# A change to a kernel

A Trainium2 kernel in raw Bass. Each change is traced through the code before it is run; then its result is given, and at the end why.

## The inputs

From the reference program:

~~~python
D_MODEL = 1024
BATCH = 1
SEQ = 256
DEPTH = 1
HEAD_DIM = 64
MIX_WIDTH = D_MODEL
A_HEADS = (MIX_WIDTH // 2) // HEAD_DIM
A_KV_HEADS = 2
B_HEADS = (MIX_WIDTH - A_HEADS * HEAD_DIM) // HEAD_DIM
B_KV_HEADS = 2
A_W = A_HEADS * HEAD_DIM
A_KV_W = A_KV_HEADS * HEAD_DIM
B_W = B_HEADS * HEAD_DIM
B_KV_W = B_KV_HEADS * HEAD_DIM
IN_WIDTH = A_W + 2 * A_KV_W + B_W + 2 * B_KV_W
Q_BLOCK = 128
WINDOW = 128
GRID_W = 64
ROPE_THETA = 10000.0
REL_BUCKETS = 32
REL_MAX_DIST = 128
N_GROUPS = 4
EXPERTS_PER_GROUP = 8
TOP_K = 2
D_EXPERT = D_MODEL // 2
EPS = 1e-6
NEG_INF = -1e30
kernel_name = "hymba_axial_window_hmoe_encoder"
_drawn_inputs = setup_inputs
def setup_inputs(seed: int = 0) -> dict:
    key = jax.random.key(seed)
    ks = jax.random.split(key, 20)
    L, D, F = DEPTH, D_MODEL, D_EXPERT
    G, E = N_GROUPS, EXPERTS_PER_GROUP
    nrm = lambda k, shape, scale: jax.random.normal(k, shape, jnp.float32) * scale
    return {
        "x": nrm(ks[0], (BATCH, SEQ, D), 1.0),
        "norm1_g": 1.0 + nrm(ks[1], (L, D), 0.02),
        "w_in": nrm(ks[2], (L, D, IN_WIDTH), D ** -0.5),
        "qn_g": 1.0 + nrm(ks[3], (L, HEAD_DIM), 0.02),
        "kn_g": 1.0 + nrm(ks[4], (L, HEAD_DIM), 0.02),
        "sink": nrm(ks[5], (L, B_HEADS), 0.5),
        "rel_bias": nrm(ks[6], (REL_BUCKETS, B_HEADS), 0.5),
        "gnorm_a": 1.0 + nrm(ks[7], (L, A_W), 0.02),
        "gnorm_b": 1.0 + nrm(ks[8], (L, B_W), 0.02),
        "w_o": nrm(ks[9], (L, MIX_WIDTH, D), MIX_WIDTH ** -0.5),
        "norm2_g": 1.0 + nrm(ks[10], (L, D), 0.02),
        "w_group": nrm(ks[11], (L, D, G), D ** -0.5),
        "b_group": nrm(ks[12], (L, G), 0.01),
        "w_expert": nrm(ks[13], (L, D, G * E), D ** -0.5),
        "b_expert": nrm(ks[14], (L, G * E), 0.01),
        "w_gate": nrm(ks[15], (L, G, E, D, F), D ** -0.5),
        "w_up": nrm(ks[16], (L, G, E, D, F), D ** -0.5),
        "w_down": nrm(ks[17], (L, G, E, F, D), F ** -0.5),
        "final_g": 1.0 + nrm(ks[18], (D,), 0.02),
    }
def setup_inputs(seed=0):
    import zlib
    import numpy as np
    out = dict(_drawn_inputs(seed))
    spreads = {}
    factors = {'kn_g': 4.1,
     'sink': 8.0,
     'gnorm_a': 9.588,
     'gnorm_b': 10.763,
     'b_group': 26.473,
     'b_expert': 34.55,
     'final_g': 8.332,
     'norm2_g': 4.556}
    for name, (base, spread) in spreads.items():
        noise = np.random.default_rng([zlib.crc32(name.encode()), seed]).standard_normal(out[name].shape)
        drawn = base * np.exp(spread * noise) if base else spread * noise
        out[name] = __import__('jax').numpy.asarray(drawn.astype(out[name].dtype))
    for name, factor in factors.items():
        out[name] = (out[name] * factor).astype(out[name].dtype)
    return out
~~~

## The kernel

This version passes the check below. Parts that the changes do not touch are left out, as marked.

~~~python
from contextlib import ExitStack
import numpy as np
import concourse.bass as bass
from concourse import mybir
F32 = mybir.dt.float32
I32 = mybir.dt.int32
BF16 = mybir.dt.bfloat16
ALU = mybir.AluOpType
ACT = mybir.ActivationFunctionType
AX_X = mybir.AxisListType.X
P = 128
D = 1024
S = 256
TT = S // P
HD = 64
KC = D // P
IN_W = 1536
# ... lines 18 to 21 left out
EXPERTS = GROUPS * PER_GROUP
F = D // 2
FC = F // P
EPS = 1e-6
NEG = -1e30
# ... lines 27 to 34 stand in the diff
PAIR_UNITS = FIXED // 2 + SORTED_PAIRS
# ... lines 36 to 44 stand in the diff
C_ALL = C_E_COL + 1
def shape_constants():
    c = np.zeros((P, C_ALL), np.float32)
    c[:, C_ID:C_ID + P] = np.eye(P)
    c[:, C_UP:C_UP + P] = np.triu(np.ones((P, P)), 1)
    c[:, C_ONE:C_ONE + P] = 1.0
    c[:, C_IOTA:C_IOTA + CAP] = np.arange(1, CAP + 1)
    half = HD // 2
    inv = np.float32(10000.0) ** (-np.arange(0, half, 2, dtype=np.float32) / np.float32(half))
    row = np.repeat(np.arange(S // GRID_W), GRID_W).astype(np.float32)[:, None] * inv
# ... lines 55 to 62 stand in the diff
    c[:, C_TIE:C_TIE + EXPERTS] = tie
    c[0:EXPERTS, C_TIE_COL] = tie
    c[0:EXPERTS, C_E_COL] = e
    rel = 2 * P - 1 - np.arange(4 * P)
    n = np.abs(rel)
    nb = BUCKETS // 2
    far = nb // 2 + (np.log(np.maximum(n, 1).astype(np.float32) / np.float32(nb // 2))
# ... lines 70 to 76 stand in the diff
    shape[axis] = n
    return v.broadcast_to(shape)
# ... lines 79 to 94 stand in the diff
    w_in_c = w_in[0].rearrange("(c p) n -> c p n", p=P)
# ... lines 96 to 102 stand in the diff
        def sem(name):
            return ctx.enter_context(nc.semaphore(name))
        ring = sb("ring", RING * SLOT)
        h = sb("h", TT * D)[:].rearrange("p (t d) -> p t d", t=TT)
        region_x = sb("region_x", 2048)
# ... lines 108 to 138 stand in the diff
        o_junk = g2b[:, 768:1024].bitcast(BF16)
        xT = region_x[:].rearrange("p (c t) -> p c t", c=KC)
        o_sb = region_x[:].rearrange("p (t d) -> p t d", t=TT)
        hTr = region_x[:].rearrange("p (c t) -> p c t", c=KC)
        xgT = region_x[:, 0:1024].rearrange("p (c s) -> p c s", c=KC)
        y_slots = region_x[:, 1024:2048]
        qk = region_q[:].rearrange("p (t b d) -> p t b d", t=TT, b=20)
# ... lines 146 to 151 stand in the diff
        place_w = region_q[:, 2048:2304]
        qkT = region_t[:].rearrange("p (b t) -> p b t", b=10)
        hn = region_t[:, 0:2048].rearrange("p (t c k) -> p t c k", t=TT, c=KC)
        v_sb = region_v[:].rearrange("p (t h d) -> p t h d", t=TT, h=4)
        probs = region_p[:].rearrange("p (b l k) -> p b l k", b=2, l=4)
# ... lines 157 to 166 stand in the diff
        sink_b = sb("sink_b", 8)
        rank1 = sb("rank1", TT * EXPERTS)[:].rearrange("p (t e) -> p t e", t=TT)
        weight = sb("weight", TT * EXPERTS)[:].rearrange("p (t e) -> p t e", t=TT)
        weight_over = sb("weight_over", TT * 32)[:].rearrange("p (t e) -> p t e", t=TT)
        over_flag = sb("over_flag", 1, I32, 1)
        expert_at = sb("expert_at", EXPERTS, I32, 1)
        neg_half = stat[:, 0:16]
        ssx, rstd1, rstd1_8 = stat[:, 16:18], stat[:, 18:20], stat[:, 20:22]
        ssq = [stat[:, 24 + 8 * t:32 + 8 * t] for t in range(TT)]
        rq = [stat[:, 40 + 8 * t:48 + 8 * t] for t in range(TT)]
        ssk = stat[:, 56:60].rearrange("p (t h) -> p t h", t=TT)
        rk = stat[:, 60:64].rearrange("p (t h) -> p t h", t=TT)
        neg_max = stat[:, 64:96].rearrange("p (s l) -> p s l", s=8)
        row_max = stat[:, 96:128].rearrange("p (s l) -> p s l", s=8)
        sink_arg = stat[:, 128:144].rearrange("p (s l) -> p s l", s=4)
        sink_exp = stat[:, 144:160].rearrange("p (s l) -> p s l", s=4)
        denom = stat[:, 160:192].rearrange("p (s l) -> p s l", s=8)
        sso = stat[:, 192:196].rearrange("p (g t) -> p g t", g=2)
        ro = stat[:, 196:200].rearrange("p (g t) -> p g t", g=2)
        ss2, rstd2 = stat[:, 200:202], stat[:, 202:204]
        ssf, rstdf = stat[:, 204:208], stat[:, 208:210]
        HALVES = [(t, slice(512 * half, 512 * half + 512)) for t in range(TT) for half in range(2)]
# ... lines 189 to 195 stand in the diff
        g_off = scratch(TT * 4).rearrange("p (t n) -> p t n", t=TT)
        g_exp = scratch(TT * 4).rearrange("p (t n) -> p t n", t=TT)
        g_hot = scratch(TT * 4).rearrange("p (t n) -> p t n", t=TT)
        el_masked = scratch(TT * 32)
        el, first_e, hot1, hot2, w8, eq8 = (scratch(TT * 8).rearrange("p (t n) -> p t n", t=TT) for _ in range(6))
        chosen = scratch(TT * 32).rearrange("p (t e) -> p t e", t=TT)
        over_max = scratch(1)
        wide_e, wide_hot = scratch(1), scratch(EXPERTS)
# ... lines 204 to 218 stand in the diff
        gains_turned, line_ready, line_cut, line_masked = map(sem, ("gains_turned", "line_ready", "line_cut", "line_masked"))
        x_turned, xT_ready, ssx_ready, rstd1_ready = map(sem, ("x_turned", "xT_ready", "ssx_ready", "rstd1_ready"))
        qkv_done, qkv_cut, rope_tables, squared, ssq_ready, rq_ready, roped, k_roped = map(sem, ("qkv_done", "qkv_cut", "rope_tables", "squared", "ssq_ready", "rq_ready", "roped", "k_roped"))
        qk_turned, qkT_ready, scored, max_ready, sink_ready, probs_ready, sink_done = map(sem, ("qk_turned", "qkT_ready", "scored", "max_ready", "sink_ready", "probs_ready", "sink_done"))
        probs_turned, probsT_dve, probsT_act, weighted_v, o_ready = map(sem, ("probs_turned", "probsT_dve", "probsT_act", "weighted_v", "o_ready"))
        sso_ready, ro_ready, mix_turned, mixT_ready, projected, h_added = map(sem, ("sso_ready", "ro_ready", "mix_turned", "mixT_ready", "projected", "h_added"))
        ss2_ready, rstd2_ready, hn_ready, h_turned, hTr_act, hTr_dve, routed, gexp_ready, e2_ready, router_ready = map(
            sem, ("ss2_ready", "rstd2_ready", "hn_ready", "h_turned", "hTr_act", "hTr_dve", "routed", "gexp_ready", "e2_ready", "router_ready"))
        gexp_asked, e2_asked, chosen_ready, ranked, flag_ready = map(sem, ("gexp_asked", "e2_asked", "chosen_ready", "ranked", "flag_ready"))
        k_squared, ssk_ready, hg_ready = map(sem, ("k_squared", "ssk_ready", "hg_ready"))
        dve_chain, pool_chain = sem("dve_chain"), sem("pool_chain")
        pick_ready, gathered, picks_turned, xg_act, xg_dve = map(sem, ("pick_ready", "gathered", "picks_turned", "xg_act", "xg_dve"))
        gate_done, up_done, silu_done, act_done, act_turned, hT_ready = map(sem, ("gate_done", "up_done", "silu_done", "act_done", "act_turned", "hT_ready"))
        down_done, y_ready, place_ready, scattered, sc_free = map(sem, ("down_done", "y_ready", "place_ready", "scattered", "sc_free"))
# ... lines 233 to 238 stand in the diff
        STEPS = [(g, jg, qt) for g in (1, 0) for qt in range(TT) for jg in range(2)]
        block = ctx.enter_context(nc.Block())
        @block.sync
        def _(sp):
# ... lines 243 to 248 stand in the diff
            sp.dma_start(gain_rows[16:24, :], norm2_g.rearrange("l (c p) -> (l c) p", p=P)).then_inc(gain_in, 16)
            for c in range(KC):
                if c == 3:
                    sp.wait_ge(line_stored, 16)
# ... lines 253 to 270 stand in the diff
            for a in range(2):
# ... lines 272 to 315 stand in the diff
                sp.wait_ge(down_done, 2 * UNITS)
                with sp.Fori(0, EXPERTS) as e:
# ... lines 318 to 325 stand in the diff
                sp.dma_start(out_t[t][:, cols], final_out[:, t, cols]).then_inc(stored, 16)
            sp.wait_ge(stored, 16 * len(HALVES))
        @block.gpsimd
        def _(pool):
# ... lines 330 to 334 left out
            def rstd(dst, src, width, cols, ready):
                link(pool.tensor_scalar(dst, src, 1.0 / width, EPS, ALU.mult, ALU.add))
                pool.tensor_tensor(dst, dst, neg_half[:, 0:cols], ALU.pow).then_inc(ready, 1)
# ... lines 338 to 342 left out
            pool.wait_ge(ssx_ready, 2)
            link(pool.tensor_scalar(rstd1, ssx, 1.0 / D, EPS, ALU.mult, ALU.add))
# ... lines 345 to 351 stand in the diff
            pool.tensor_copy(sv[:, :, 0, :], gv[:, :, 1, :])
            link(pool.tensor_copy(sv[:, :, 1, :], gv[:, :, 0, :]))
            for a in range(2):
                pool.tensor_tensor(rope_c[:, a], cos, bcast(gains[:, a, :], 1, TT), ALU.mult)
                last = pool.tensor_tensor(rope_s[:, a], sin, bcast(gswap[:, a, :], 1, TT), ALU.mult)
# ... lines 357 to 362 left out
            link(pool.tensor_scalar(rk, ssk, 1.0 / HD, EPS, ALU.mult, ALU.add))
# ... lines 364 to 374 left out
            pool.tensor_tensor(k2, k2, bcast(rk, 3, HD), ALU.mult).then_inc(k_roped, 1)
            for t in range(TT):
# ... lines 377 to 381 left out
                rstd(rq[t], ssq[t], HD, 8, rq_ready)
            for k, (g, t) in enumerate(((1, 0), (1, 1), (0, 0), (0, 1))):
                pool.wait_ge(sso_ready, k + 1)
                rstd(ro[:, g, t:t + 1], sso[:, g, t:t + 1], D // 2, 1, ro_ready)
            pool.wait_ge(g2_in, 16)
            pool.wait_ge(scored, 8)
            for t in range(TT):
                pool.wait_ge(ss2_ready, t + 1)
                rstd(rstd2[:, t:t + 1], ss2[:, t:t + 1], D, 1, rstd2_ready)
                pool.tensor_tensor(hn[:, t].rearrange("p c k -> p k c"), h[:, t, :].rearrange("p (k c) -> p k c", c=KC),
                                   g2b[:].rearrange("p (k c) -> p k c", c=KC), ALU.mult).then_inc(hg_ready, 1)
            for t in range(TT):
                pool.wait_ge(ssf_ready, 2 * t + 2)
# ... lines 395 to 397 left out
        def _(act):
            act.dma_start(onehot_sb, onehot).then_inc(onehot_in, 16)
# ... lines 400 to 403 left out
            act.dma_start(router_b[:, 0:4], b_group[0].partition_broadcast(P)).then_inc(router_in, 16)
            act.dma_start(router_b[:, 4:36], b_expert[0].partition_broadcast(P)).then_inc(router_in, 16)
# ... lines 406 to 408 left out
            act.activation(junk, h[:, 0, :], ACT.Square, accum_out=ssx[:, 0:1]).then_inc(ssx_ready, 1)
# ... lines 410 to 413 left out
            act.activation(junk, h[:, 1, :], ACT.Square, accum_out=ssx[:, 1:2]).then_inc(ssx_ready, 1)
# ... lines 415 to 418 left out
            def cut(t, n, bank):
# ... lines 420 to 426 left out
                else:
                    b0, scale = (10, r8) if n == QB else (0, r1)
                    dst = qk[:, t, b0:b0 + 8, :].rearrange("p (j g) d -> p g j d", g=2)
# ... lines 430 to 439 left out
            def exps(s):
                g, jg, qt = STEPS[s]
                act.wait_ge(max_ready, s + 1)
                for l in range(4):
                    if g:
                        src = probs[:, s % 2, l, :]
                    else:
                        src = ps[2 * (s % 2) + l // 2][:, (l % 2) * 256:(l % 2) * 256 + 256]
# ... lines 448 to 454 left out
            def cut_probs(s):
                act.wait_ge(probs_turned, 2 * s + 2)
                if s >= 2:
                    act.wait_ge(weighted_v, s - 1)
                act.activation(probsT[:, s % 2, 1], ps[5][:].rearrange("p (l q) -> p l q", l=4), ACT.Copy).then_inc(probsT_act, 1)
            def square_o(g, t, k):
# ... lines 461 to 464 left out
                act.activation(o_junk, w, ACT.Square, accum_out=sso[:, g, t:t + 1]).then_inc(sso_ready, 1)
            for s in range(8):
# ... lines 467 to 477 left out
                if s == 4:
                    act.dma_start(router_w[:, :, 0:4], w_group[0].rearrange("(c p) n -> p c n", p=P)).then_inc(router_w_in, 16)
                    act.dma_start(router_w[:, :, 4:36], w_expert[0].rearrange("(c p) n -> p c n", p=P)).then_inc(router_w_in, 16)
# ... lines 481 to 487 left out
            act.dma_start(g2b[:], norm2_g[0].partition_broadcast(P)).then_inc(g2_in, 16)
            act.wait_ge(h_added, 6)
            act.activation(h_junk, h[:, 0, :], ACT.Square, accum_out=ss2[:, 0:1]).then_inc(ss2_ready, 1)
# ... lines 491 to 496 left out
            act.activation(h_junk, h[:, 1, :], ACT.Square, accum_out=ss2[:, 1:2]).then_inc(ss2_ready, 1)
# ... lines 498 to 500 left out
                act.activation(hn[:, t], hn[:, t], ACT.Copy, scale=rstd2[:, t:t + 1]).then_inc(hn_ready, 1)
            act.wait_ge(gexp_asked, 1)
# ... lines 503 to 509 stand in the diff
                act.activation(xgT[:, 0:4, :], ps[GD0][:].rearrange("p (c s) -> p c s", c=4), ACT.Copy).then_inc(xg_act, 1)
            def silu(i):
# ... lines 512 to 515 left out
            def down_out(i):
                act.wait_ge(scattered, 4 * i + 4)
                for half in range(2):
                    act.wait_ge(down_done, 2 * i + 1 + half)
                    act.activation(y_slots[:, 512 * half:512 * half + 512], ps[GD0 + half][:], ACT.Copy).then_inc(y_ready, 1)
            gathered_out(0)
            act.wait_ge(ranks_turned, 1)
            act.activation(ranks_T[0:EXPERTS, :], ps[SC0][0:EXPERTS, :], ACT.Copy).then_inc(ranks_cut, 1)
            silu(0)
            for i in range(1, UNITS):
                gathered_out(i)
# ... lines 527 to 530 left out
            over = act.value_load(over_flag[0:1, 0:1], min_val=0, max_val=1)
            with act.If(over > 0):
                with act.Fori(0, EXPERTS) as e:
                    for t in range(TT):
                        act.wait_ge(ov_gu, e * TT + (t + 1))
                        act.activation(silu_sb, ps[0][:], ACT.Silu).then_inc(ov_silu, 1)
# ... lines 537 to 543 stand in the diff
            def link(ins):
# ... lines 545 to 547 left out
            dve.wait_ge(gains_turned, 1)
# ... lines 549 to 584 left out
            def cut_probs(s):
                dve.wait_ge(probs_turned, 2 * s + 1)
                if s >= 2:
                    dve.wait_ge(weighted_v, s - 1)
                dve.tensor_copy(probsT[:, s % 2, 0], ps[4][:].rearrange("p (l q) -> p l q", l=4)).then_inc(probsT_dve, 1)
            def outputs(s):
                g, jg, qt = STEPS[s]
                dve.wait_ge(weighted_v, s + 1)
# ... lines 593 to 599 left out
                for a in range(2):
                    dst = o_sb[:, qt, 512 * g + 256 * a + 128 * jg:512 * g + 256 * a + 128 * jg + 128]
# ... lines 602 to 608 left out
            def add_projection(g, t, half, k, bank):
                dve.wait_ge(projected, k)
# ... lines 611 to 613 left out
                dve.scalar_tensor_tensor(part, ps[bank][:], ro[:, g, t:t + 1], part, ALU.mult, ALU.add).then_inc(h_added, 1)
# ... lines 615 to 617 left out
            def rotate(t):
# ... lines 619 to 632 left out
                dve.tensor_tensor(qt_, qt_, bcast(rq[t], 2, HD), ALU.mult).then_inc(roped, 1)
# ... lines 634 to 736 left out
            def make_picks(ranks, weights, e0, n_e, chain_at):
                r1, wt = ranks[:, :, bass.ds(e0, n_e)], weights[:, :, bass.ds(e0, n_e)]
# ... lines 739 to 744 left out
            def gathered_out(i):
                dve.wait_ge(gathered, 2 * i + 2)
                dve.tensor_copy(xgT[:, 4:8, :], ps[GD1][:].rearrange("p (c s) -> p c s", c=4)).then_inc(xg_dve, 1)
            def hT_out(i):
                dve.wait_ge(act_turned, i + 1)
                dve.tensor_copy(hT, ps[TR][:].rearrange("p (c s) -> p c s", c=FC)).then_inc(hT_ready, 1)
            def product(i):
                dve.wait_ge(silu_done, i + 1)
                dve.wait_ge(up_done, i + 1)
                dve.tensor_tensor(act_sb, silu_sb, ps[UP][:], ALU.mult).then_inc(act_done, 1)
# ... lines 755 to 765 left out
            dve.engine_nop().then_inc(sc_free, 2)
# ... lines 767 to 773 stand in the diff
            link(dve.tensor_scalar(wide_e[0:EXPERTS], place[0:EXPERTS], float(2 * PAIR_UNITS), float(HALF_CAP), ALU.is_le, ALU.mult))
            dve.tensor_tensor(wide_hot[0:EXPERTS], ident[0:EXPERTS, 0:EXPERTS],
# ... lines 776 to 786 stand in the diff
            link(dve.tensor_tensor(weight_over, rank1, bcast(cap_e, 1, TT), ALU.is_gt))
# ... lines 788 to 794 left out
            def unit_step(i):
                hT_out(i - 1)
                gathered_out(i)
                dve.wait_ge(picks_turned, i + 1)
                make_picks(rank_s, weight_s, first_expert(i + 1), ways(i + 1), base + i)
# ... lines 800 to 806 left out
            gathered_out(UNITS - 1)
# ... lines 808 to 812 left out
            over = dve.value_load(over_flag[0:1, 0:1], min_val=0, max_val=1)
            with dve.If(over > 0):
                ov_nT_sb = slots[3].rearrange("p (c t) -> p c t", c=16)
# ... lines 816 to 822 left out
                with dve.Fori(0, EXPERTS) as e:
                    for t in range(TT):
# ... lines 825 to 828 left out
                        dve.tensor_copy(hT, ps[2][:].rearrange("p (c s) -> p c s", c=FC)).then_inc(ov_hT, 1)
# ... lines 830 to 841 left out
        def _(pe):
            pe.wait_ge(onehot_in, 32)
            pe.matmul(ps[7][0:8, :], relb_sb, onehot_sb, start=True, stop=True).then_inc(line_ready, 1)
            pe.wait_ge(consts_in, 16)
            pe.wait_ge(gain_in, 16 * 4)
            pe.transpose(ps[6][:, 0:24], gain_rows[0:24, :], ident[0:24, 0:24]).then_inc(gains_turned, 1)
# ... lines 848 to 859 left out
            def qkv(t, n, c, bank):
                if n == KV:
                    cols = w_in_sb[:, c, 512:1536].rearrange("p (g w) -> p g w", w=256)[:, 0::3, :]
                else:
                    cols = w_in_sb[:, c, 768:1280] if n == QB else w_in_sb[:, c, 0:512]
# ... lines 865 to 882 left out
            def scores(s):
# ... lines 884 to 892 left out
                for j in range(2):
                    for half in range(2):
                        rows = slice(64 * half, 64 * half + 64)
                        last = pe.matmul(ps[2 * (s % 2) + half][:, 256 * j:256 * j + 256],
# ... lines 897 to 899 left out
            def turn_probs(s):
                pe.wait_ge(probs_ready, s + 1)
                for kt in range(TT):
                    if s >= 1:
                        pe.wait_ge((probsT_dve, probsT_act)[kt], s)
                    for l in range(4):
                        last = pe.transpose(ps[4 + kt][:, l * P:(l + 1) * P], probs[:, s % 2, l, kt * P:(kt + 1) * P], ident)
                    last.then_inc(probs_turned, 1)
            def weigh_v(s):
# ... lines 909 to 917 left out
                last.then_inc(weighted_v, 1)
            def turn_mix(g, t, bank):
                pe.wait_ge(o_ready, 4 * (1 - g) + 2 * t + 2)
# ... lines 921 to 927 stand in the diff
            pe.wait_ge(qkv_cut, 3)
# ... lines 929 to 938 left out
            for s in range(8):
# ... lines 940 to 959 left out
                if s == 2:
# ... lines 961 to 967 stand in the diff
                if s == 5:
# ... lines 969 to 973 left out
            turn_mix(0, 0, 0)
# ... lines 975 to 981 stand in the diff
            project(0, 0, 1, 2)
# ... lines 983 to 987 left out
            def router_logits(t, chunks):
                for c in chunks:
                    last = pe.matmul(ps[2][:, 36 * t:36 * t + 36], hTr[:, c, t * P:(t + 1) * P], router_w[:, c, :],
                                     start=(c == 0), stop=(c == KC - 1))
# ... lines 992 to 998 left out
            router_logits(0, range(KC))
# ... lines 1000 to 1020 left out
            def turn_picks(i):
                if i > 0:
                    pe.wait_ge(place_ready, i)
                for t in range(TT):
                    last = pe.transpose(ps[PW][:, t * P:(t + 1) * P], pick_w[:, t, :], ident)
# ... lines 1026 to 1028 left out
            def landed(f):
                pe.wait_ge(slot_in[fill_slot(f)], 16 * fill_count(f))
            def products(i, n_e, f, bank, done, pieces=None):
# ... lines 1032 to 1035 left out
                for c in range(KC):
                    for a in range(n_e):
                        rows = expert_rows(n_e, a)
                        last = pe.matmul(ps[bank][rows, :], xgT[:, c, rows], slots[fill_slot(f + a)][:, c * F:(c + 1) * F],
                                         start=(c == 0), stop=(c == KC - 1))
                    if pieces and c % 2 and c < KC - 1:
                        last.then_inc(pieces, 1)
                last.then_inc(done, 1)
# ... lines 1044 to 1050 stand in the diff
                    rows = expert_rows(n_e, a)
                    last = pe.matmul(ps[GD0 + half][rows, :], hT[:, c, rows],
                                     slots[fill_slot(f + a)][:, c * D + 512 * half:c * D + 512 * half + 512],
                                     start=(c == 0), stop=(c == FC - 1))
                return last
            def down(i, n_e, f, after):
# ... lines 1057 to 1059 left out
                for half in range(2):
                    pe.wait_ge((xg_act, xg_dve)[half], after + 1)
                    for c in range(FC):
                        last = down_chunk(n_e, f, half, c)
# ... lines 1064 to 1071 left out
                    last.then_inc(scattered, 1)
                return last
# ... lines 1074 to 1100 stand in the diff
                scatter(i - 1)
                turn_act(i)
            pe.wait_ge(hT_ready, UNITS)
            for c in range(FC):
                pe.wait_ge(last_in[c], 16 * 4)
                for half in range(2):
                    last = down_chunk(4, fill_at(UNITS - 1, 2, 0), half, c)
                    if c == FC - 1:
# ... lines 1109 to 1111 left out
            over = pe.value_load(over_flag[0:1, 0:1], min_val=0, max_val=1)
            with pe.If(over > 0):
                ov_nT_sb = slots[3].rearrange("p (c t) -> p c t", c=16)
                for t in range(TT):
# ... lines 1116 to 1119 left out
                    for b in range(2):
                        for c in range(4):
                            last = pe.transpose(ps[5 + b][:, c * P:(c + 1) * P], hn[:, t, 4 * b + c, :], ident)
                    last.then_inc(ov_turned, 1)
                pe.wait_ge(ov_nT, TT)
                with pe.Fori(0, EXPERTS) as e:
                    pe.wait_ge(ov_in, e * 48 + 48)
                    for t in range(TT):
                        for bank in range(2):
                            for c in range(KC):
                                last = pe.matmul(ps[bank][:], ov_nT_sb[:, c, t * P:(t + 1) * P],
                                                 slots[bank][:, c * F:(c + 1) * F], start=(c == 0), stop=(c == KC - 1))
# ... lines 1132 to 1138 stand in the diff
                            for c in range(FC):
                                last = pe.matmul(ps[3 + half][:], hT[:, c, :],
                                                 slots[2][:, c * D + 512 * half:c * D + 512 * half + 512],
                                                 start=(c == 0), stop=(c == FC - 1))
# ... lines 1143 to 1146 left out
_INS = ["x", "norm1_g", "w_in", "qn_g", "kn_g", "sink", "rel_bias", "gnorm_a", "gnorm_b", "w_o", "norm2_g",
        "w_group", "b_group", "w_expert", "b_expert", "w_gate", "w_up", "w_down", "final_g"]
def kernel(**inputs):
    import numpy as _np
# ... lines 1151 to 1160 stand in the diff
        args.append(nc.dram_tensor(f"in_{name}_dram", a.shape, _mybir.dt.from_np(a.dtype), kind="ExternalInput").ap())
    out = nc.dram_tensor("out_dram", (1, S, D), F32, kind="ExternalOutput").ap()
# ... lines 1163 to 1165 left out
~~~

## The check

Each version is built for the chip and then run in the instruction-level simulator with its race detector on. The run must end, and the outputs must be finite and agree with the reference within bounds. A version can fail by a data race, a semaphore race, a deadlock, NaN or inf, wrong values, a read of memory that it has not written, or a refusal by the build. The simulator fills memory that was never written with NaN and refuses most reads of bytes that still belong to an earlier tile.

## Change 1, to the kernel above

~~~diff
--- before.py
+++ after.py
@@ -27,8 +27,7 @@
 CAP = 64
 HALF_CAP = CAP // 2
 SLOT = 4096
-RING = 9
-FIRST_FILL = 5
+RING = 11
 PIECES = FC
 FIXED = 4
 SORTED_PAIRS = 2
@@ -36,9 +35,7 @@
 QUAD_UNITS = (EXPERTS - 2 * PAIR_UNITS) // 4
 UNITS = PAIR_UNITS + QUAD_UNITS
 C_ID, C_UP, C_ONE, C_IOTA = 0, 128, 256, 384
-C_COS = C_IOTA + CAP
-C_SIN = C_COS + TT * HD
-C_ORD = C_SIN + TT * HD
+C_ORD = C_IOTA + CAP
 C_TIE = C_ORD + 8
 C_TIE_COL = C_TIE + EXPERTS
 C_E_COL = C_TIE_COL + 1
@@ -55,8 +52,7 @@
     col = np.tile(np.arange(GRID_W), S // GRID_W).astype(np.float32)[:, None] * inv
     ang = np.concatenate([row, row, col, col], -1).reshape(TT, P, HD).transpose(1, 0, 2)
     sign = np.tile(np.repeat(np.array([-1.0, 1.0], np.float32), half // 2), 2)
-    c[:, C_COS:C_COS + TT * HD] = np.cos(ang).reshape(P, -1)
-    c[:, C_SIN:C_SIN + TT * HD] = (np.sin(ang) * sign).reshape(P, -1)
+    rope = np.concatenate([np.cos(ang).reshape(P, -1), (np.sin(ang) * sign).reshape(P, -1)], 1)
     c[:, C_ORD:C_ORD + 8] = np.arange(8, 0, -1)
     e = np.arange(EXPERTS)
     tie = np.where(e < FIXED, 1000.0 - e, (EXPERTS - 1 - e) / 64.0)
@@ -70,7 +66,7 @@
                      / np.float32(np.log(WINDOW / (nb // 2))) * np.float32(nb - nb // 2)).astype(np.int32)
     bucket = np.where(rel > 0, nb, 0) + np.where(n < nb // 2, n, np.minimum(far, nb - 1))
     onehot = (np.arange(BUCKETS)[:, None] == bucket[None, :]).astype(np.float32)
-    return c, onehot
+    return c, rope, onehot
 def bcast(ap, axis, n):
     v = ap.unsqueeze(axis)
     shape = list(v.shape)
@@ -79,16 +75,16 @@
 def fill_slot(f):
     return f % RING
 def fill_count(f):
-    return f // RING + (0 if f % RING < 3 else 1)
+    return f // RING + 1
 def ways(u):
     return 2 if u < PAIR_UNITS else 4
 def first_expert(u):
     return 2 * u if u < PAIR_UNITS else 2 * PAIR_UNITS + 4 * (u - PAIR_UNITS)
 def fill_at(u, m, a):
-    return FIRST_FILL + 3 * first_expert(u) + ways(u) * m + a
+    return 3 * first_expert(u) + ways(u) * m + a
 FILLED_BY = {fill_at(u, m, a): (u, m) for u in range(UNITS) for m in range(3) for a in range(ways(u))}
 def build_encoder(nc, x, norm1_g, w_in, qn_g, kn_g, sink, rel_bias, gnorm_a, gnorm_b, w_o, norm2_g,
-                  w_group, b_group, w_expert, b_expert, w_gate, w_up, w_down, final_g, consts, onehot, out):
+                  w_group, b_group, w_expert, b_expert, w_gate, w_up, w_down, final_g, consts, rope, onehot, out):
     bias_line = nc.dram_tensor("bias_line", [8, 4 * P], F32, kind="Internal").ap()
     x_t = x.rearrange("b (t p) d -> (b t) p d", p=P)
     out_t = out.rearrange("b (t p) d -> (b t) p d", p=P)
@@ -96,7 +92,7 @@
     w_o_c = w_o[0].rearrange("(c p) n -> p c n", p=P)
     gate_e = w_gate[0].rearrange("g e (p c) f -> (g e) p (c f)", p=P)
     up_e = w_up[0].rearrange("g e (p c) f -> (g e) p (c f)", p=P)
-    down_e = w_down[0].rearrange("g e (c p) d -> (g e) p c d", p=P)
+    down_e = w_down[0].rearrange("g e (p c) d -> (g e) p (c d)", p=P)
     with ExitStack() as ctx:
         def sb(name, cols, dt=F32, parts=P):
             return ctx.enter_context(nc.sbuf_tensor(name, [parts, cols], dt))
@@ -108,31 +104,33 @@
         region_q = sb("region_q", 2560)
         region_t = sb("region_t", 2560)
         region_v = sb("region_v", TT * 4 * 65)
-        region_p = sb("region_p", 2048)
-        region_s = sb("region_s", 2048)
         cst = sb("cst", C_ALL)
         g2b = sb("g2b", D)
-        stat = sb("stat", 256)
+        stat = sb("stat", 212)
         ident = cst[:, C_ID:C_ID + P]
         upper = cst[:, C_UP:C_UP + P]
         ones = cst[:, C_ONE:C_ONE + P]
         iota1 = cst[:, C_IOTA:C_IOTA + CAP]
-        cos = cst[:, C_COS:C_COS + TT * HD].rearrange("p (t d) -> p t d", t=TT)
-        sin = cst[:, C_SIN:C_SIN + TT * HD].rearrange("p (t d) -> p t d", t=TT)
         order8 = cst[:, C_ORD:C_ORD + 8]
         tie_row = cst[0:EXPERTS, C_TIE:C_TIE + EXPERTS]
         tie_col = cst[0:EXPERTS, C_TIE_COL:C_TIE_COL + 1]
         expert_col = cst[0:EXPERTS, C_E_COL:C_E_COL + 1]
         slots = [ring[:, s * SLOT:(s + 1) * SLOT] for s in range(RING)]
-        w_in_sb = ring[:, 0:KC * IN_W].rearrange("p (c n) -> p c n", c=KC)
-        w_o_sb = ring[:, 3 * SLOT:5 * SLOT].rearrange("p (c n) -> p c n", c=KC)
-        early = slots[3]
+        W_IN_SLOT, W_O1_SLOT, SOFTMAX_SLOT, EARLY_SLOT = 5, 8, 9, 10
+        w_in_sb = ring[:, W_IN_SLOT * SLOT:(W_IN_SLOT + 3) * SLOT].rearrange("p (c n) -> p c n", c=KC)
+        w_o_sb = [slots[s].rearrange("p (c n) -> p c n", c=4) for s in (EARLY_SLOT, W_O1_SLOT)]
+        region_p = slots[SOFTMAX_SLOT][:, 0:2048]
+        region_s = slots[SOFTMAX_SLOT][:, 2048:4096]
+        early = slots[EARLY_SLOT]
         bias_sb = early[:, 0:3072].rearrange("p (h j) -> p h j", h=8)
         rope_c = early[:, 3072:3328].rearrange("p (a t d) -> p a t d", a=2, t=TT)
         rope_s = early[:, 3328:3584].rearrange("p (a t d) -> p a t d", a=2, t=TT)
         gains = early[:, 3584:3712].rearrange("p (a d) -> p a d", a=2)
         gswap = early[:, 3712:3840].rearrange("p (a d) -> p a d", a=2)
-        gain_rows = early[0:24, 3840:3968]
+        rope_in = early[:, 3840:4096]
+        cos = rope_in[:, 0:TT * HD].rearrange("p (t d) -> p t d", t=TT)
+        sin = rope_in[:, TT * HD:2 * TT * HD].rearrange("p (t d) -> p t d", t=TT)
+        gain_rows = region_t[0:24, 0:128]
         junk = g2b[:]
         q_tmp = g2b[:, 0:512].rearrange("p (h d) -> p h d", h=8)
         k_tmp = g2b[:, 512:768].rearrange("p (t h d) -> p t h d", t=TT, h=2)
@@ -146,6 +144,7 @@
         mixT = region_q[:, 0:2048].rearrange("p (g t c k) -> p g t c k", g=2, t=TT, c=4)
         hT = region_q[:, 0:512].rearrange("p (c s) -> p c s", c=FC)
         act_sb = region_q[:, 512:1024]
+        act_c = act_sb.rearrange("p (k c) -> p c k", c=FC)
         silu_sb = region_q[:, 1024:1536]
         pick = region_q[:, 1536:1792].rearrange("p (t s) -> p t s", t=TT)
         pick_w = region_q[:, 1792:2048].rearrange("p (t s) -> p t s", t=TT)
@@ -157,10 +156,11 @@
         onehot_sb = region_p[0:BUCKETS, 0:512]
         relb_sb = region_p[0:BUCKETS, 512:520]
         line_sb = region_p[0:8, 1024:1536]
-        final_out = region_p[:].rearrange("p (t d) -> p t d", t=TT)
+        final_out = region_t[:, 0:2048].rearrange("p (t d) -> p t d", t=TT)
         probsT = region_s[:].rearrange("p (b k l q) -> p b k l q", b=2, k=TT, l=4)
-        h_junk = region_p[:, 1024:2048]
-        final_gb = region_s[:, 0:1024]
+        h_junk = region_q[:, 2048:2560].bitcast(BF16)
+        final_gb = g2b[:]
+        sq_junk = region_q[:, 0:512]
         gT = sb("gT", 24)
         router_w = region_t[:, 2048:2048 + KC * 36].rearrange("p (c n) -> p c n", c=KC)
         router_b = sb("router_b", 36)
@@ -189,7 +189,7 @@
         at = [0]
         def scratch(n):
             at[0] += n
-            return region_p[:, at[0] - n:at[0]]
+            return region_q[:, at[0] - n:at[0]]
         logits = scratch(TT * 36).rearrange("p (t n) -> p t n", t=TT)
         gmax, gsum, gw, top = scratch(TT), scratch(TT), scratch(TT), scratch(TT)
         m1, m2, e2, w1, w2 = (scratch(TT) for _ in range(5))
@@ -204,15 +204,17 @@
         counts, cap_e, above_cap = scratch(EXPERTS), scratch(EXPERTS), scratch(EXPERTS)
         key_row, key_col, place = scratch(EXPERTS), scratch(1), scratch(1)
         key_above, place_hot = scratch(EXPERTS), scratch(EXPERTS)
-        ranks_T = scratch(2 * TT * P)
-        sorted_rw = scratch(2 * TT * EXPERTS).rearrange("p (w t e) -> p w t e", w=2, t=TT)
+        ranks_T = region_v[:, 0:2 * TT * P]
+        sorted_rw = region_t[:, 2048 + KC * 36:2048 + KC * 36 + 2 * TT * EXPERTS].rearrange("p (w t e) -> p w t e", w=2, t=TT)
         rank_s, weight_s = sorted_rw[:, 0], sorted_rw[:, 1]
-        assert at[0] <= 2048
+        assert at[0] <= 1024
         ps = [ctx.enter_context(nc.psum_tensor(f"bank{b}", [P, 512], F32)) for b in range(8)]
         GATE, UP, GD0, GD1, TR, PW, SC0, SC1 = range(8)
         consts_in, x_in, small_in, line_stored, bias_in, gain_in = map(sem, ("consts_in", "x_in", "small_in", "line_stored", "bias_in", "gain_in"))
         x1_in, onehot_in, g2_in, final_g_in, router_in, router_w_in = map(sem, ("x1_in", "onehot_in", "g2_in", "final_g_in", "router_in", "router_w_in"))
         w_in_in = [sem(f"w_in_in{c}") for c in range(KC)]
+        w_o_in = [sem(f"w_o_in{g}") for g in range(2)]
+        rope_in_sem = sem("rope_in")
         gate_pieces, first_pieces_in = sem("gate_pieces"), sem("first_pieces_in")
         last_in = [sem(f"last_down_in{c}") for c in range(FC)]
         slot_in = [sem(f"slot_in{s}") for s in range(RING)]
@@ -233,6 +235,7 @@
         ov_turned, ov_nT, ov_free, ov_in, ov_gu, ov_silu, ov_act, ov_act_turned, ov_hT, ov_y, ov_added = map(
             sem, ("ov_turned", "ov_nT", "ov_free", "ov_in", "ov_gu", "ov_silu", "ov_act", "ov_act_turned", "ov_hT", "ov_y", "ov_added"))
         ssf_ready, rstdf_ready, out_ready, stored = map(sem, ("ssf_ready", "rstdf_ready", "out_ready", "stored"))
+        ordered = sem("ordered")
         ranks_turned, ranks_cut, places_ready, ranks_sorted, sorted_ready, order_ready = map(
             sem, ("ranks_turned", "ranks_cut", "places_ready", "ranks_sorted", "sorted_ready", "order_ready"))
         KV, QB, QA = range(3)
@@ -243,6 +246,7 @@
             sp.dma_start(cst[:], consts).then_inc(consts_in, 16)
             for t, arrived in enumerate((x_in, x1_in)):
                 sp.dma_start(h[:, t, :], x_t[t]).then_inc(arrived, 16)
+            sp.dma_start(rope_in, rope).then_inc(rope_in_sem, 16)
             sp.dma_start(gain_rows[0:8, :], norm1_g.rearrange("l (c p) -> (l c) p", p=P)).then_inc(gain_in, 16)
             sp.dma_start(gain_rows[8:12, :], gnorm_a.rearrange("l (c p) -> (l c) p", p=P)).then_inc(gain_in, 16)
             sp.dma_start(gain_rows[12:16, :], gnorm_b.rearrange("l (c p) -> (l c) p", p=P)).then_inc(gain_in, 16)
@@ -253,18 +257,12 @@
                 if c == 7:
                     sp.wait_ge(bias_in, 16)
                 sp.dma_start(w_in_sb[:, c, :], w_in_c[c]).then_inc(w_in_in[c], 16)
-            sp.dma_start(w_o_sb[:, 4:8, :], w_o_c[:, 4:8, :]).then_inc(slot_in[4], 16)
+            sp.dma_start(w_o_sb[1], w_o_c[:, 4:8, :]).then_inc(w_o_in[1], 16)
             def load(u, m, a, expert):
                 f = fill_at(u, m, a)
                 s = fill_slot(f)
                 src = (gate_e, up_e, down_e)[m]
-                if m == 2:
-                    dst = slots[s].rearrange("p (c d) -> p c d", c=FC)
-                    one = src[bass.ds(expert, 1)].rearrange("a p c d -> (a p) c d")
-                else:
-                    dst = slots[s]
-                    one = src[bass.ds(expert, 1)].rearrange("a p n -> (a p) n")
-                sp.dma_start(dst, one).then_inc(slot_in[s], 16)
+                sp.dma_start(slots[s], src[bass.ds(expert, 1)].rearrange("a p n -> (a p) n")).then_inc(slot_in[s], 16)
             def wait_used(f):
                 u, m = FILLED_BY[f - RING]
                 sp.wait_ge((gate_done, up_done, down_done)[m], (u + 1) * (2 if m == 2 else 1))
@@ -272,44 +270,52 @@
                 load(0, 0, a, a)
             for a in range(2):
                 load(0, 1, a, a)
+            load(0, 2, 0, 0)
             sp.wait_ge(qkv_done, 4)
-            for a in range(2):
-                load(0, 2, a, a)
+            load(0, 2, 1, 1)
+            load(1, 0, 0, 2)
+            load(1, 0, 1, 3)
             sp.wait_ge(max_ready, 4)
             sp.wait_ge(roped, 2)
             sp.wait_ge(k_roped, 1)
-            sp.wait_ge(gains_turned, 1)
-            sp.dma_start(w_o_sb[:, 0:4, :], w_o_c[:, 0:4, :]).then_inc(slot_in[3], 16)
-            load(1, 0, 0, 2)
+            sp.dma_start(w_o_sb[0], w_o_c[:, 0:4, :]).then_inc(w_o_in[0], 16)
+            sp.wait_ge(projected, 4)
+            load(1, 1, 0, 2)
+            sp.wait_ge(weighted_v, 8)
+            load(1, 1, 1, 3)
             sp.wait_ge(projected, 8)
-            load(1, 0, 1, 3)
-            load(1, 1, 0, 2)
-            up_slot, down_slot = slots[fill_slot(fill_at(1, 1, 1))], slots[fill_slot(fill_at(1, 2, 0))]
+            load(1, 2, 0, 2)
+            def order_of(u):
+                e0 = first_expert(u)
+                return [sp.value_load(expert_at[0:1, e0 + a:e0 + a + 1], min_val=0, max_val=EXPERTS - 1) for a in range(ways(u))]
+            down_fill, gate_fill = fill_at(1, 2, 1), fill_at(2, 0, 0)
+            down_slot, gate_slot = slots[fill_slot(down_fill)], slots[fill_slot(gate_fill)]
             for c in range(PIECES):
                 if c < PIECES - 1:
                     sp.wait_ge(gate_pieces, c + 1)
                 else:
                     sp.wait_ge(gate_done, 1)
                 cols = slice(c * SLOT // PIECES, (c + 1) * SLOT // PIECES)
-                landing = [first_pieces_in] * 2 if c < PIECES - 1 else [slot_in[fill_slot(fill_at(1, 1, 1))], slot_in[fill_slot(fill_at(1, 2, 0))]]
-                sp.dma_start(up_slot[:, cols], up_e[3][:, cols]).then_inc(landing[0], 16)
-                sp.dma_start(down_slot[:, cols], down_e[2][:, c]).then_inc(landing[1], 16)
-            wait_used(fill_at(1, 2, 1))
-            load(1, 2, 1, 3)
-            sp.wait_ge(order_ready, 1)
+                sp.dma_start(down_slot[:, cols], down_e[3][:, cols]).then_inc(first_pieces_in if c < PIECES - 1 else slot_in[fill_slot(down_fill)], 16)
+                if c == 0:
+                    sp.wait_ge(order_ready, 1)
+                    experts = order_of(2)
+                sp.dma_start(gate_slot[:, cols], gate_e[bass.ds(experts[0], 1), :, cols].rearrange("a p n -> (a p) n")).then_inc(
+                    first_pieces_in if c < PIECES - 1 else slot_in[fill_slot(gate_fill)], 16)
             for u in range(2, UNITS):
-                e0 = first_expert(u)
-                experts = [sp.value_load(expert_at[0:1, e0 + a:e0 + a + 1], min_val=0, max_val=EXPERTS - 1) for a in range(ways(u))]
+                if u > 2:
+                    experts = order_of(u)
                 for m in range(3 if u < UNITS - 1 else 2):
                     for a in range(ways(u)):
-                        wait_used(fill_at(u, m, a))
-                        load(u, m, a, experts[a])
+                        if (u, m, a) != (2, 0, 0):
+                            wait_used(fill_at(u, m, a))
+                            load(u, m, a, experts[a])
             for a in range(4):
                 wait_used(fill_at(UNITS - 1, 2, a))
             for c in range(FC):
                 for a in range(4):
                     sp.dma_start(slots[fill_slot(fill_at(UNITS - 1, 2, a))][:, c * D:(c + 1) * D],
-                                 down_e[bass.ds(experts[a], 1), :, c].rearrange("a p d -> (a p) d")).then_inc(last_in[c], 16)
+                                 down_e[bass.ds(experts[a], 1), :, c * D:(c + 1) * D].rearrange("a p d -> (a p) d")).then_inc(last_in[c], 16)
             sp.wait_ge(flag_ready, 1)
             over = sp.value_load(over_flag[0:1, 0:1], min_val=0, max_val=1)
             with sp.If(over > 0):
@@ -318,8 +324,7 @@
                     sp.wait_ge(ov_free, e + 1)
                     sp.dma_start(slots[0], gate_e[bass.ds(e, 1)].rearrange("a p n -> (a p) n")).then_inc(ov_in, 16)
                     sp.dma_start(slots[1], up_e[bass.ds(e, 1)].rearrange("a p n -> (a p) n")).then_inc(ov_in, 16)
-                    sp.dma_start(slots[2].rearrange("p (c d) -> p c d", c=FC),
-                                 down_e[bass.ds(e, 1)].rearrange("a p c d -> (a p) c d")).then_inc(ov_in, 16)
+                    sp.dma_start(slots[2], down_e[bass.ds(e, 1)].rearrange("a p n -> (a p) n")).then_inc(ov_in, 16)
                 sp.wait_ge(ov_in, 48 * EXPERTS)
             for k, (t, cols) in enumerate(HALVES):
                 sp.wait_ge(out_ready, k + 1)
@@ -345,7 +350,7 @@
             link(pool.tensor_tensor(rstd1, rstd1, neg_half[:, 0:2], ALU.pow))
             pool.tensor_scalar(rstd1_8, rstd1, HD ** -0.5, None, ALU.mult).then_inc(rstd1_ready, 1)
             pool.wait_ge(small_in, 16 * 2)
-            pool.wait_ge(consts_in, 16)
+            pool.wait_ge(rope_in_sem, 16)
             link(pool.tensor_scalar(gains[:, 0, :], gains[:, 0, :], HD ** -0.5, None, ALU.mult))
             gv = gains.rearrange("p a (b u d) -> p (a b) u d", b=2, u=2)
             sv = gswap.rearrange("p a (b u d) -> p (a b) u d", b=2, u=2)
@@ -503,7 +508,6 @@
             act.activation(g_exp, g_off, ACT.Exp).then_inc(gexp_ready, 1)
             act.wait_ge(e2_asked, 1)
             act.activation(e2, m2, ACT.Exp).then_inc(e2_ready, 1)
-            act.wait_ge(weighted_v, 8)
             act.dma_start(final_gb, final_g.partition_broadcast(P)).then_inc(final_g_in, 16)
             def gathered_out(i):
                 act.wait_ge(gathered, 2 * i + 1)
@@ -537,7 +541,7 @@
                 act.wait_ge(ov_added, TT * EXPERTS)
             for k, (t, cols) in enumerate(HALVES):
                 act.wait_ge(sc_free, 4 * (UNITS - 1) + k + 3)
-                act.activation(final_out[:, t, cols], h[:, t, cols], ACT.Square, accum_out=ssf[:, k:k + 1]).then_inc(ssf_ready, 1)
+                act.activation(sq_junk, h[:, t, cols], ACT.Square, accum_out=ssf[:, k:k + 1]).then_inc(ssf_ready, 1)
         @block.vector
         def _(dve):
             n = [0]
@@ -767,7 +771,6 @@
             dve.tensor_copy(counts, ps[1][:, 64:96])
             dve.tensor_tensor(key_row[0:EXPERTS], ps[1][0:EXPERTS, 64:96], tie_row, ALU.add)
             link(dve.tensor_tensor(key_col[0:EXPERTS], ps[1][0:EXPERTS, 96:97], tie_col, ALU.add))
-            gathered_out(0)
             link(dve.tensor_tensor(key_above[0:EXPERTS], key_row[0:EXPERTS],
                                    key_col[0:EXPERTS].broadcast_to([EXPERTS, EXPERTS]), ALU.is_ge))
             link(dve.tensor_reduce(place[0:EXPERTS], key_above[0:EXPERTS], AX_X, ALU.add))
@@ -776,11 +779,13 @@
                               wide_e[0:EXPERTS].broadcast_to([EXPERTS, EXPERTS]), ALU.mult)
             dve.tensor_tensor(place_hot[0:EXPERTS], iota1[0:EXPERTS, 0:EXPERTS],
                               place[0:EXPERTS].broadcast_to([EXPERTS, EXPERTS]), ALU.is_equal).then_inc(places_ready, 1)
+            gathered_out(0)
+            dve.wait_ge(ordered, 1)
+            dve.tensor_copy(expert_at[:], ps[SC1][0:1, 128:128 + EXPERTS]).then_inc(order_ready, 1)
             dve.wait_ge(picks_turned, 1)
             make_picks(rank1, weight, 2, 2, n[0] + 1)
             n[0] += 1
             dve.wait_ge(ranks_sorted, 1)
-            dve.tensor_copy(expert_at[:], ps[SC1][0:1, 128:128 + EXPERTS]).then_inc(order_ready, 1)
             dve.tensor_copy(sorted_rw, ps[SC1][:, 0:128].rearrange("p (w t e) -> p w t e", w=2, t=TT)).then_inc(sorted_ready, 1)
             dve.wait_ge(sorted_ready, 1)
             link(dve.tensor_scalar(cap_e, ps[SC1][:, 192:192 + EXPERTS], float(HALF_CAP), None, ALU.add))
@@ -921,7 +926,7 @@
                 turn(ps[bank], [o_sb[:, t, 512 * g + c * P:512 * g + (c + 1) * P] for c in range(4)], mix_turned)
             def project(g, t, half, bank):
                 for c in range(4 * g, 4 * g + 4):
-                    last = pe.matmul(ps[bank][:], mixT[:, 1 - g, t, c - 4 * g, :], w_o_sb[:, c, 512 * half:512 * half + 512],
+                    last = pe.matmul(ps[bank][:], mixT[:, 1 - g, t, c - 4 * g, :], w_o_sb[g][:, c - 4 * g, 512 * half:512 * half + 512],
                                      start=(c == 4 * g), stop=(c == 4 * g + 3))
                 last.then_inc(projected, 1)
                 return last
@@ -961,7 +966,7 @@
                     turn_mix(1, 0, 7)
                 if s == 3:
                     pe.wait_ge(mixT_ready, 1)
-                    pe.wait_ge(slot_in[4], 16)
+                    pe.wait_ge(w_o_in[1], 16)
                     project(1, 0, 0, 7)
                 if s == 4:
                     project(1, 0, 1, 7)
@@ -975,7 +980,7 @@
             pe.wait_ge(h_added, 3)
             project(1, 1, 1, 7)
             weigh_v(7)
-            pe.wait_ge(slot_in[3], 16)
+            pe.wait_ge(w_o_in[0], 16)
             pe.wait_ge(mixT_ready, 3)
             project(0, 0, 0, 1)
             turn_mix(0, 1, 4)
@@ -1044,7 +1049,7 @@
             def turn_act(i):
                 pe.wait_ge(act_done, i + 1)
                 for c in range(FC):
-                    last = pe.transpose(ps[TR][:, c * P:(c + 1) * P], act_sb[:, c * P:(c + 1) * P], ident)
+                    last = pe.transpose(ps[TR][:, c * P:(c + 1) * P], act_c[:, c, :], ident)
                 last.then_inc(act_turned, 1)
             def down_chunk(n_e, f, half, c):
                 for a in range(n_e):
@@ -1074,27 +1079,28 @@
             pe.wait_ge(hn_ready, 2)
             gather_half(0, 0)
             gather_half(0, 1)
+            pe.wait_ge(places_ready, 1)
+            pe.matmul(ps[SC1][0:1, 128:128 + EXPERTS], expert_col, place_hot[0:EXPERTS], start=True, stop=True).then_inc(ordered, 1)
             turn_picks(0)
             for k in range(2 * TT):
                 last = pe.transpose(ps[SC0][0:EXPERTS, k * P:(k + 1) * P], (rank1, weight)[k // TT][:, k % TT, :], ident)
             last.then_inc(ranks_turned, 1)
             products(0, 2, fill_at(0, 0, 0), GATE, gate_done, gate_pieces)
             pe.wait_ge(ranks_cut, 1)
-            pe.wait_ge(places_ready, 1)
             pe.matmul(ps[SC1][:, 192:192 + EXPERTS], ones[0:EXPERTS], wide_hot[0:EXPERTS], start=True, stop=True)
-            pe.matmul(ps[SC1][0:1, 128:128 + EXPERTS], expert_col, place_hot[0:EXPERTS], start=True, stop=True)
             for k in range(2 * TT):
                 last = pe.matmul(ps[SC1][:, EXPERTS * k:EXPERTS * (k + 1)], ranks_T[0:EXPERTS, k * P:(k + 1) * P],
                                  place_hot[0:EXPERTS], start=True, stop=True)
             last.then_inc(ranks_sorted, 1)
             products(0, 2, fill_at(0, 1, 0), UP, up_done)
-            pe.wait_ge(first_pieces_in, 16 * 2 * (PIECES - 1))
             pe.nop().then_inc(scattered, 4)
             turn_act(0)
             for i in range(1, UNITS):
                 gather_half(i, 0)
                 gather_half(i, 1)
                 turn_picks(i)
+                if i == 2:
+                    pe.wait_ge(first_pieces_in, 16 * 2 * (PIECES - 1))
                 down(i - 1, ways(i - 1), fill_at(i - 1, 2, 0), i)
                 products(i, ways(i), fill_at(i, 0, 0), GATE, gate_done)
                 products(i, ways(i), fill_at(i, 1, 0), UP, up_done)
@@ -1132,7 +1138,7 @@
                         last.then_inc(ov_gu, 1)
                         pe.wait_ge(ov_act, e * TT + (t + 1))
                         for c in range(FC):
-                            last = pe.transpose(ps[2][:, c * P:(c + 1) * P], act_sb[:, c * P:(c + 1) * P], ident)
+                            last = pe.transpose(ps[2][:, c * P:(c + 1) * P], act_c[:, c, :], ident)
                         last.then_inc(ov_act_turned, 1)
                         pe.wait_ge(ov_hT, e * TT + (t + 1))
                         for half in range(2):
@@ -1151,10 +1157,10 @@
     import concourse.bacc as _bacc
     from concourse import mybir as _mybir
     from concourse.bass_utils import run_bass_kernel_spmd as _run
-    nc = _bacc.Bacc("TRN2", target_bir_lowering=False, num_devices=1)
+    nc = _bacc.Bacc("TRN2", target_bir_lowering=False, num_devices=1, dynamic_dma_scratch_size=1024)
     arrays, args = {}, []
-    consts, onehot = shape_constants()
-    every = [(n, inputs[n]) for n in _INS] + [("consts", consts), ("onehot", onehot)]
+    consts, rope, onehot = shape_constants()
+    every = [(n, inputs[n]) for n in _INS] + [("consts", consts), ("rope", rope), ("onehot", onehot)]
     for name, value in every:
         a = _np.ascontiguousarray(value)
         arrays[f"in_{name}_dram"] = a
~~~

### Trace

1. Hunks in order.
   - RING goes 9 to 11 and FIRST_FILL goes. cos/sin leave `cst` for a `rope` input.
   - `fill_count` and `fill_at` are renumbered. `down_e` changes from `(c p)` to `(p c)`.
   - `region_p` and `region_s` move into slot 9, `w_in` into slots 5-7, `w_o` into slots 10 and 8, and `early` into slot 10. `gain_rows` moves to `region_t`.
   - `act_c`, `final_out`, `h_junk`, `final_gb`, `sq_junk`, scratch, `ranks_T` and `sorted_rw` get new homes.
   - New semaphores are `w_o_in`, `rope_in_sem` and `ordered`.
   - SP's load order and piece loads change. Pool waits for rope. ACT drops `weighted_v` 8.
   - DVE and PE move the expert order earlier. The DMA scratch becomes 1024.

2. Space in bytes per partition.
   - Ring 11*16384 = 180224; h 8192; region_x 8192; region_q 10240; region_t 10240; region_v 2080.
   - cst: C_ALL = 448+8+32+1+1 = 490 columns, 1960. g2b 4096; stat 848; gT 96; router_b 144; sink_b 32.
   - rank1, weight and weight_over 768; over_flag 4; expert_at 128. Sum 227244.
   - The Trainium skill gives 224 KiB, 229376, before the descriptor scratch. Less 1024 leaves about 228200, so about 900 bytes remain. Whether 1024 bytes of scratch suffice for any Pool DMA depends on lines left out.

3. Ring numbers: PAIR_UNITS 4, QUAD_UNITS 6, UNITS 10.
   - Unit 0 has fills 0-5. Unit 1 has 6-11, so its last down fill uses slot 0. Unit 2 starts at fill 12, slot 1.
   - In a middle trip, unit 4 has fills 24-35; fill 35 waits for fill 24, its own gate, which PE reaches without it.
   - Unit 9's down fills are 92-95, slots 4-7. Fill 95 waits for fill 84, gate of unit 9, already loaded. No cycle appears.

4. Do early loads overwrite `w_in`? Slots 0-4 are loaded at once and `w_in` occupies 5-7. Slots 5, 6 and 7 follow `sp.wait_ge(qkv_done, 4)`. The earlier version refilled the first two `w_in` slots after that wait, but the third only after `max_ready`. The lines incrementing `qkv_done` are left out. If four is not the whole count, slot 7, which holds chunks 6-7 and part of 5, could still be read. This stays an open risk, not a finding.

5. Slot 8 holds `w_o_sb[1]`. `load(1, 1, 0, 2)` waits for `projected` 4. The g=1 projections precede `project(0, 0, 0, 1)`, so four means all of g=1. Slot 10 is refilled by `load(1, 2, 0, 2)` after `projected` 8. Its earlier w_o load waits for `max_ready` 4, `roped` 2 and `k_roped` 1, covering bias and rope data. The dropped `gains_turned` wait matches `gain_rows` leaving the slot.

6. Slot 9 holds probs and probsT. `load(1, 1, 1, 3)` follows `weighted_v` 8, after PE has transposed all probs and consumed all probsT. Later uses of the old regions have moved: scratch, `h_junk`, `final_out`, `final_gb`. ACT's dropped `weighted_v` wait guarded only `region_s`.

7. Scratch in `region_q` totals 566 columns: 72+8+10+24+64+96+64+1+33+96+34+64. It overlaps hT (0:512) and act_sb (512:1024).
   - `place_hot` is at 534:566, under act_sb. `product(0)` waits for `up_done`, which follows PE's reads of `place_hot`.
   - `wide_hot` and `cap_e` lie under hT, written by `hT_out(0)` after `act_turned`.
   - mixT has been consumed before the router's logits exist.

8. Other overlays.
   - `h_junk` is `region_q` 2048:2560, beyond mixT. ACT waits for `h_added` 6, long after qk was transposed.
   - `sorted_rw` is `region_t` 2336:2464, just past router_w. `ranks_T` takes 512 of v's 520 columns after V is dead.
   - `final_gb` overwrites g2b, last read by Pool's hn product. ACT's scaling reads that product before the DMA; the exact wait line is left out.
   - `final_out` covers hn, whose last gather precedes the final `sc_free`.
   - `sq_junk` is never read, and only ACT writes it then. hT's last read precedes `sc_free`.

9. Down layout: row f = 4p+c sits at partition p, columns c*D. `act_c[:, c, :]` takes columns 4k+c, so hT partition k holds f = 4k+c. The overflow transpose and `last_in` slices agree.

10. Pieces: `gate_pieces` rises after chunks 1, 3 and 5. Piece c frees 1024 columns, two 512-column chunks, in slots 0 and 1. The last pair waits for `gate_done` 1 and raises `slot_in[0]` and `slot_in[1]` to 32. `landed(11)` and `landed(12)` need 2*16. The other six DMAs give 96, matched by PE's wait at i == 2, before `down(1)`.

11. Order: PE waits for `places_ready`, writes SC1 128:160 and raises `ordered`. DVE copies it to `expert_at` and raises `order_ready`; SP then does `order_of(2)`. DVE raises `places_ready` before `gathered_out(0)`, so no cycle.
    - Can PE's later SC1 matmuls meet DVE's copy? Those target 192:224 and 0:128, disjoint bytes but the same bank. PE waits on `ranks_cut`, which comes from ACT. No printed wait names `order_ready` on PE.
    - The Trainium skill says two engines on one bank and quadrant at once collide, even at disjoint columns.
    - Between them PE runs six transposes and sixteen 512-column matmuls of `products(0)`, while the copy is 32 elements on one partition. Simultaneous access is therefore remote, though nothing printed excludes it.

12. Renamed values: `rope` is passed between `consts` and `onehot` in both lists. Pool waits for `rope_in_sem` before reading cos and sin. `ssf` ends at column 210 of 212.

13. Weighing: no certain failure appears. The SC1 bank overlap comes first among possible faults, as a race; slot 7 against `qkv_done` 4 is second, resting on unseen lines. The riskiest closed new access is the slot 9 load, closed by `sp.wait_ge(weighted_v, 8)`. A pass is forecast with modest confidence.

Verdict before the run: it passes the check (chance of passing: 60 in 100).

### Result

The version failed with a data race.

~~~text
PsumBankConflict: PSUM bank conflict (core 0): PE WRITE(bank7) and the earlier DVE READ(bank7) both use PSUM bank 7, partitions 0-31, and nothing orders them: the earlier instruction is DVE instruction #176 and engine PE is only synchronized with DVE instructions through #175.
Prior Instruction I-1446 : DVE TensorCopy wait:S[ordered]>=1 out=[dt.int32@expert_at_set:[[32, 1], [1, 32]]] in=[dt.float32@bank7_set+128:[[512, 1], [1, 32]]]  update:S[order_ready]++1
Current Instruction I-2224 :  PE Matmult wait:S[ranks_cut]>=1 out=[dt.float32@bank7_set+192:[[512, 128], [1, 32]]] in=[dt.float32@region_q_set+340:[[2560, 32], [1, 32]], dt.float32@cst_set+256:[[490, 32], [1, 128]]] start_tensor_calc=True stop_tensor_calc=True tile_size=(32, 128) tile_position=(0, 0) 
~~~

## Trying a fix

Step 11 found this fault. PE's `wide_hot` matmul writes bank7 at 192 while waiting only for `ranks_cut`; DVE #176 reads bank7 at 128. The repair needs PE to wait for `order_ready` 1 before that first later SC1 matmul.

~~~diff
--- before.py
+++ after.py
@@ -1088,4 +1088,5 @@
             products(0, 2, fill_at(0, 0, 0), GATE, gate_done, gate_pieces)
             pe.wait_ge(ranks_cut, 1)
+            pe.wait_ge(order_ready, 1)
             pe.matmul(ps[SC1][:, 192:192 + EXPERTS], ones[0:EXPERTS], wide_hot[0:EXPERTS], start=True, stop=True)
             for k in range(2 * TT):
~~~

`order_ready` rises when the DVE copy completes, so the 192:224 matmul and all four sorting matmuls follow the read. The new wait closes no cycle: the copy needs only `gathered` 2 and `ordered` 1, both raised earlier by PE, and the count stays one. No space is added. The remaining risk is a second fault that this one hid, such as slot 7 against `qkv_done` 4 or a new overlay resting on left-out waits. Chance of passing: 77 in 100.

The patched version failed with a data race.

~~~text
RaceCondition: Single-core race (core 0)
WRITE(region_q) without proper synchronization with prior op WRITE(region_q) which is Activation instruction #124, but this WRITE is only synchronized with Activation instructions through #123.
Prior Instruction I-1127 : ACT Activation wait:S[sc_free]>=39 out=[dt.float32@region_q_set:[[2560, 128], [1, 512]], dt.float32@stat_set+204:[[212, 128], [1, 1]]] in=[dt.float32@h_set:[[2048, 128], [1, 512]], 0, 1, 0] func=ActivationFunctionType.Square  update:S[ssf_ready]++1
Current Instruction I-1129 : ACT Activation wait:S[sc_free]>=40 out=[dt.float32@region_q_set:[[2560, 128], [1, 512]], dt.float32@stat_set+205:[[212, 128], [1, 1]]] in=[dt.float32@h_set+512:[[2048, 128], [1, 512]], 0, 1, 0] func=ActivationFunctionType.Square  update:S[ssf_ready]++1
~~~

### A second try, on top of the first

The bank 7 conflict is gone, so the first cause was right; another fault that it hid now shows. With `UNITS` 10, `4 * (UNITS - 1) + k + 3` gives 39 for k = 0 and 40 for k = 1, the waits of I-1127 and I-1129. Both ACT squares write `region_q` columns 0:512. The second is synchronized with ACT only through #123, while the earlier write is #124. `sc_free` counts scatter-side progress, not the end of the previous square. The change set this off by replacing `final_out[:, t, cols]`, four disjoint targets, with the one `sq_junk`. Step 8 dismissed it as ACT's own writes. Each square after the first must wait for its predecessor's completion: `ssf_ready` k. This keeps the new layout, covers all four halves and adds no writer to `region_t`.

~~~diff
--- before.py
+++ after.py
@@ -542,4 +542,6 @@
             for k, (t, cols) in enumerate(HALVES):
                 act.wait_ge(sc_free, 4 * (UNITS - 1) + k + 3)
+                if k:
+                    act.wait_ge(ssf_ready, k)
                 act.activation(sq_junk, h[:, t, cols], ACT.Square, accum_out=ssf[:, k:k + 1]).then_inc(ssf_ready, 1)
         @block.vector
~~~

Before square k exactly k earlier squares have raised `ssf_ready`, so waits for 1, 2 and 3 order every pair of writes to `sq_junk`. Each counted increment is issued earlier by ACT and the next follows the wait, so neither a deadlock nor a semaphore race arises. The printed Pool waits for 2 and 4 keep their meaning. The remaining risk lies just after: the final writes and stores through `final_out` in `region_t`, whose lines are partly left out. Chance of passing: 82 in 100.

The patched version passed the check.

The run confirms that both waits together pass the check; the patched version was not run on a chip. The run of the first try had already shown the bank 7 message gone. `act.wait_ge(ssf_ready, k)` cures the second fault by real order and keeps `sq_junk`. No result depends on which square's write to `sq_junk` lands last, because the junk data is never read. This wait therefore gives the detector the order it asks for but protects no output value, unlike the wait for `order_ready`. Disjoint 512-column targets for the four squares would be another place to mend.

## Why change 1 failed

The deciding rule is stated by the message and by the Trainium skill's PSUM page: two engines must not use one bank and quadrant at once, even at disjoint columns. Before the change, the copy to `expert_at` stood after `dve.wait_ge(ranks_sorted, 1)`, which followed all of these PE matmuls.

The second fault is in SBUF. The check asks for an order between these two writes of the same bytes even though ACT issues both and nobody reads the result: issue order does not show that the earlier write has completed. Before the change, each `Square` wrote its own slice of `final_out`, so no such pair existed.

On a chip, simultaneous access would raise `PSUM_COLLISION` and spoil data. The six transposes and sixteen matmuls between may keep the accesses apart in time, so actual harm there is unclear and not run.

The trace in hindsight. Step 11 went wrong in its closing. It found the exact pair, cited the bank-and-quadrant rule and wrote that "No printed wait names `order_ready`" on PE. It then called the overlap "remote" because six transposes and sixteen matmuls lie between. That let elapsed time stand in for order. The check includes a race detector, which asks whether something orders the accesses.

The printed code already pointed to the missing order, though some of PE's lines are left out. `ranks_cut` is raised by ACT's copy of `ranks_T`, and the `ranks_turned` that ACT awaits comes from PE, so that chain never passes through the DVE copy.

Step 13 repeated the slip by ranking this first among possible faults and still forecasting a pass. Step 8 missed the second fault: it noted that `sq_junk` is never read and that only ACT writes it then, but did not ask what orders one square's write after another's.

Step 4's worry about slot 7 and `qkv_done` is not confirmed: neither message names that pair, and the patched version passed with that wait unchanged. Step 12 has a slip without effect: `ssf` ends at column 208, and it is `rstdf` that ends at 210.

To carry over. When a PSUM read is moved ahead of later matmuls into the same bank, look for a semaphore that carries the reader's completion back to PE; disjoint columns and intervening work on PE do not order the two engines. When separate ACT outputs are folded into one junk buffer, the check wants its writes ordered as well, although one engine issues them; separate targets need no such order.
